# A change to a kernel

A Trainium2 kernel in raw Bass. Each change is traced through the code before it is run; then its result is given, and at the end why.

## The inputs

From the reference program:

~~~python
D_MODEL = 2048
BATCH = 1
SEQ = 256
DEPTH = 1
N_MEM = 256
NORM_EPS = 1e-6
NEG_INF = -1e30
A_HEADS = 12
A_KV_HEADS = 4
A_HEAD_DIM = 64
A_WIDTH = A_HEADS * A_HEAD_DIM
A_KV_WIDTH = A_KV_HEADS * A_HEAD_DIM
WINDOW = 128
BLOCK = 128
ROPE_THETA = 10000.0
R_HEADS = 12
R_HEAD_DIM = 64
R_WIDTH = R_HEADS * R_HEAD_DIM
DECAY_LORA = 64
ICLR_LORA = 64
N_DIR = 2
GN_EPS = 64e-5
R_SHIFT_WIDTH = 3 * R_WIDTH + N_DIR * DECAY_LORA + N_DIR * ICLR_LORA
X_HEADS = 4
X_HEAD_DIM = 128
X_WIDTH = X_HEADS * X_HEAD_DIM
N_BRANCH = 3
IN_WIDTH = (2 * A_WIDTH + 2 * A_KV_WIDTH + R_SHIFT_WIDTH + R_WIDTH
            + 2 * X_WIDTH + N_BRANCH * D_MODEL)
_first_inputs = first_inputs
_narrow_inputs = first_inputs
N_META = 16
POOL_WIDTH = D_MODEL
POOL_WINDOWS = (2, 4, 8, 16)
POOL_GROUPS = len(POOL_WINDOWS)
POOL_GROUP_DIM = POOL_WIDTH // POOL_GROUPS
LRU_WIDTH = D_MODEL
LRU_HEAD_DIM = 256
LRU_HEADS = LRU_WIDTH // LRU_HEAD_DIM
CONV_WIDTH = 4
LRU_C = 8.0
D_FF = 4 * D_MODEL
def setup_inputs(seed=0):
    out = dict(first_inputs(seed))
    for name, value in second_inputs(seed + 1).items():
        if name != "x":
            out[name + "_2"] = value
    for name, value in third_inputs(seed + 2).items():
        if name != "x":
            out[name + "_3"] = value
    return out
def setup_inputs(seed=0):
    import zlib
    import numpy as np
    out = dict(_drawn_inputs(seed))
    spreads = {}
    factors = {'meta_tokens_2': 8.0,
     'norm1_g_2': 8.0,
     'w_in_2': 3.139,
     'pool_w_2': 3.396,
     'pool_scale_2': 8.0,
     'conv_w_2': 64.0,
     'conv_b_2': 64.0,
     'gate_a_w_2': 64.0,
     'gate_a_b_2': 64.0,
     'gate_x_w_2': 64.0,
     'gate_x_b_2': 64.0,
     'lru_lambda_2': 64.0,
     'w_out_2': 3.13,
     'norm2_g_2': 64.0,
     'ln1_b_3': 2.698}
    for name, (base, spread) in spreads.items():
        noise = np.random.default_rng([zlib.crc32(name.encode()), seed]).standard_normal(out[name].shape)
        drawn = base * np.exp(spread * noise) if base else spread * noise
        out[name] = __import__('jax').numpy.asarray(drawn.astype(out[name].dtype))
    for name, factor in factors.items():
        out[name] = (out[name] * factor).astype(out[name].dtype)
    return out
~~~

## The kernel

This version passes the check below. Parts that the changes do not touch are left out, as marked.

~~~python
import numpy as np
import concourse.bass as bass
from concourse import mybir
from contextlib import ExitStack
P = 128
D = 2048
KT = D // P
T = 256
META = 16
TM = META + T
NB = T // P
HALF = KT // 2
UNIT = HALF * P
RING = 4
A_HEADS, A_KV, HD = 12, 4, 64
A_T = A_HEADS * HD // P
# ... lines 17 to 24 left out
N_BRANCH = 3
# ... lines 26 to 28 left out
CONV2 = 4
# ... lines 30 to 46 left out
FIRST = {}
# ... lines 48 to 53 left out
N_UNITS = 2 * (N_TILES + PAD)
# ... lines 55 to 76 left out
def constants():
# ... lines 78 to 88 left out
    half = HD // 2
# ... lines 90 to 114 left out
    def at(self, name, it=None):
        n = self.place[name] + 1
        return n if it is None else it * len(self.names) + n
    def done(self, ins, name):
        assert self.names[self.cursor % len(self.names)] == name, (name, self.names[self.cursor % len(self.names)])
        self.cursor += 1
        ins.then_inc(self.sem, 1)
def need(eng, steps, name, it=None):
    eng.wait_ge(steps.sem, steps.at(name, it))
class Tile:
    def __init__(self, first, t, loops=()):
        self.first, self.t, self.loops = first, t, tuple(loops)
    def sum(self, c, m):
        for reg, per in self.loops:
            c = reg * (per * m) + c
        return c
    def units(self, c):
        return self.sum(2 * (self.first + self.t) + c, 2)
    def local(self, m=1, c=0):
        return self.sum(m * self.t + c, m)
    def later(self):
        return Tile(self.first, self.t + RING // 2, self.loops)
    @property
    def parity(self):
        return (self.first + self.t) % 2
# ... lines 140 to 153 stand in the diff
        body(Tile(first, t, loops))
def build(nc, stream, consts, params, w2, a2, wgu, memT, xT, metaT, out):
    F, R = mybir.dt.float32, mybir.dt.float32r
# ... lines 157 to 159 left out
    with ctx:
# ... lines 161 to 166 left out
        def at(name, offset, shape, dtype=F):
            size = 4 * int(np.prod(shape[1:]))
            assert offset + size <= slab, (name, offset + size - slab)
            return nc.alloc_sbuf_tensor_at(name, list(shape), dtype, offset=base + offset)
# ... lines 171 to 178 left out
        lam_sb = at("lam_sb", 72 * K, [P, 6, 16])
        hw_sb = at("hw_sb", 72 * K + 384, [P, 24])
        RSTD = 72 * K + 512
        B = 74 * K
        banks = [ctx.enter_context(nc.psum_tensor(f"bank{b}", [P, 512], F)) for b in range(8)]
        def const(name):
            return cst[:, CCOL[name]:CCOL[name] + dict(CONSTS)[name]]
        def col(name, k):
# ... lines 187 to 206 stand in the diff
                                        ALU.subtract).then_inc(lo_ready, 1)
        def tile_done(eng, tile):
            eng.wait_ge(units_used, tile.units(2))
        def product(dst, moving, slot, j, kt, first, last, n=T):
# ... lines 211 to 215 left out
        def full_tile(pe, tile, moving, n=T, before=None):
            dst = banks[tile.parity][:, 0:n]
            for k in range(2):
                if before is not None:
                    before(k)
                pe.wait_ge(lo_ready, tile.units(k + 1))
                for j in range(HALF):
                    kt = HALF * k + j
# ... lines 224 to 230 stand in the diff
                elif entry is not None:
# ... lines 232 to 238 stand in the diff
            if hooks and not tile.loops and tile.t in hooks:
                hooks[tile.t]()
        in_cst, in_par, in_lora, in_res, in_meta, stored = (
            sem(n) for n in ("in_cst", "in_par", "in_lora", "in_res", "in_meta", "stored"))
        in_x, in_mem = ([sem(f"{n}{q}") for q in range(4)] for n in ("in_x", "in_mem"))
        class Norm:
# ... lines 245 to 251 left out
            def act_tile(self, act, kt):
                nc.scalar.activation(self.dst[:, kt, 0], self.src[:, kt], ACT.Identity, scale=col(self.g, kt)).then_inc(self.hi, 1)
            def dve_tile(self, v, kt, count):
                v.wait_ge(self.hi, count)
                nc.vector.scalar_tensor_tensor(self.dst[:, kt, 1], self.src[:, kt], col(self.g, kt),
                                               self.dst[:, kt, 0].bitcast(F), ALU.mult, ALU.subtract).then_inc(self.lo, 1)
# ... lines 258 to 270 left out
            def pe(self, pe):
                pe.wait_ge(self.sums, 2 * KT + 1)
                nc.tensor.matmul(banks[2][:, 0:self.n], const("ones"), self.acc[:], start=True, stop=True).then_inc(self.stat, 1)
            def act_root(self, act):
                act.wait_ge(self.stat, 1)
                nc.scalar.activation(self.std[:], banks[2][:, 0:self.n], ACT.Sqrt, bias=EPS, scale=1.0 / D).then_inc(self.rooted, 1)
            def dve_rstd(self, v):
                v.wait_ge(self.rooted, 1)
                nc.vector.reciprocal(self.rstd[:], self.std[:]).then_inc(self.known, 1)
                v.wait_ge(self.known, 1)
            def ready(self, pe, k):
                pe.wait_ge(self.lo, HALF * (k + 1))
        hx = at("hx", B, [P, KT, 2, T], R)
        sg = at("sg", B + 32 * K, [P, KT, T])
        pl = at("pl", B + 48 * K, [P, 14, T])
        rkv = at("rkv", B + 62 * K, [P, 20, T])
        mkv = at("mkv", B + 82 * K, [P, 8, T])
        Z = B + 90 * K
        mem_raw = at("mem_raw", B + 62 * K, [P, KT, T])
        mem_hl = at("mem_hl", Z, [P, KT, 2, T], R)
        x_raw = at("x_raw", B + 32 * K, [P, KT, T])
        x_norm = Norm("x_norm", x_raw, T, "norm_g", hx, B + 122 * K)
# ... lines 293 to 305 stand in the diff
            def body(tile):
                hooked(tile, hooks)
                tile_done(v, tile)
                if tile.loops or tile.t >= 2:
                    v.wait_ge(out_sem, tile.local(1, -1))
                nc.vector.tensor_tensor(tmp[:, tile.t % 2], banks[tile.parity][:, 0:T], rstd, ALU.mult).then_inc(pre_sem, 1)
                split_lo(v, tile.later())
            run_tiles(v, phase, 2, body)
        def act_func_phase(act, phase, tmp, pre_sem, dst, func, out_sem, hooks=None):
            def body(tile):
                split_hi(act, tile.later())
                hooked(tile, hooks)
                act.wait_ge(pre_sem, tile.local(1, 1))
                nc.scalar.activation(dst[:, tile.local()], tmp[:, tile.t % 2], func).then_inc(out_sem, 1)
            run_tiles(act, phase, 2, body)
        def act_split_phase(act, phase, hooks=None):
# ... lines 322 to 328 stand in the diff
        def dve_shift(v):
# ... lines 330 to 332 left out
            def body(tile):
# ... lines 334 to 340 stand in the diff
                nc.vector.scalar_tensor_tensor(s[:], s[:], 0.5, p[:, 1:T + 1], ALU.mult,
                                               ALU.subtract).then_inc(shift_step, 1)
# ... lines 343 to 348 stand in the diff
        tmp_at = at("tmp_at", Z, [P, 8, T])
# ... lines 350 to 386 left out
        def act_attn(act):
            need_sem = plain_out
            act.wait_ge(need_sem, COUNT["plain"])
# ... lines 390 to 403 left out
            for u in list(U_ALL) + [None]:
                if u is not None:
# ... lines 406 to 409 left out
                    for n in range(len(blocks)):
                        src = sc[u % 2][:, n] if u < A_T else sc_bank(u, 0)[:, T * n:T * n + T]
                        last = nc.scalar.activation(pr[u % 2][:, n], src, ACT.Exp, bias=ngm[:, u, n:n + 1],
                                                    scale=1.0 if u < A_T else P ** -0.5, accum_out=sm[:, u, n:n + 1])
# ... lines 414 to 978 left out
        def rnd(tile, c, m):
            return tile.loops[-1][0] * m + c if tile.loops else c
# ... lines 981 to 989 stand in the diff
                    nc.scalar.activation(gt[:, b], gpre[:, b], ACT.Sigmoid,
                                         bias=col("gate_b", rnd(tile, KT * b, 1))).then_inc(gate_out, 1)
# ... lines 992 to 997 stand in the diff
                m, b = rnd(tile, 0, 1), tile.t % 4
                tile_done(v, tile)
                if b < N_BRANCH:
                    nc.vector.tensor_tensor(gpre[:, b], banks[tile.parity][:, 0:T], x_norm.rstd[:], ALU.mult).then_inc(gate_pre, 1)
                    split_lo(v, tile.later())
                    return
                v.wait_ge(gate_out, rnd(tile, 3, 3))
# ... lines 1005 to 1017 stand in the diff
            def body(tile):
                b = tile.t % 4
                if b < N_BRANCH:
                    if b == 2 or tile.loops:
                        pe.wait_ge(gate_pre, rnd(tile, 1 if b == 2 else 0, 3))
                    full_tile(pe, tile, hx)
                    return
                if tile.loops:
                    pe.wait_ge(mg_step, rnd(tile, -2, 5))
                for k in range(2):
                    pe.wait_ge(lo_ready, tile.units(k + 1))
                    for j in range(HALF):
                        kt = HALF * k + j
                        n, (a, z) = next((n, s) for n, s in enumerate(SPANS) if s[0] <= kt < s[1])
                        last = product(banks[2 + n][:, 0:T], yhl, (2 * tile.parity + k) % RING, j, kt, kt == a, kt == z - 1)
                    last.then_inc(units_used, 1)
            run_tiles(pe, "merge1", 4, body)
        def dve_wout1(v):
            v.wait_ge(in_res, 16)
            v.wait_ge(in_meta, 16)
            def body(tile):
# ... lines 1039 to 1052 stand in the diff
        HL, PO = HP[:, :, 0], HP[:, :, 1]
        mg2 = at("mg2", B + 17 * K, [P, KT, 2, T], R)
        Z2 = B + 83 * K
        norm1 = Norm("norm1", X1, TM, "norm1_g", u1, B + 128 * K)
# ... lines 1057 to 1070 left out
        def bank_user(t):
# ... lines 1072 to 1074 left out
                    return POOL_T * OWN_ORDER[t][0] + OWN_ORDER[t][1]
# ... lines 1076 to 1085 stand in the diff
            v.wait_ge(gpool_out, KT)
            for tile, g, j, n in own_tiles("pool"):
                b, window = n % 2, POOL_WINDOWS[g]
                tile_done(v, tile)
                if j == OWN:
# ... lines 1091 to 1093 left out
                                                       ALU.mult, ALU.mult).then_inc(po_out, 1)
# ... lines 1095 to 1101 stand in the diff
                nc.vector.tensor_tensor(df[b][:], cs[b][:, META:], cs[b][:, META - window:TM - window], ALU.subtract).then_inc(vp_step, 1)
                v.wait_ge(vp_step, 3 * n + 2)
# ... lines 1104 to 1109 stand in the diff
                    user = bank_user(tile.t)
                    if user is None:
# ... lines 1112 to 1119 left out
                for k in range(2):
                    pe.wait_ge(lo_ready, tile.units(k + 1))
# ... lines 1122 to 1125 left out
                    last.then_inc(units_used, 1)
        LP = CONV2 - 1
        vl = [at(f"vl{b}", Z2 + 1216 * b, [P, TM + LP]) for b in range(2)]
        xa = at("xa", Z2 + 2432, [P, TM])
        xc = [at(f"xc{b}", Z2 + 2432 + 1088 * (1 + 4 * b), [P, 4, TM]) for b in range(2)]
        xchl = at("xchl", Z2 + 2432 + 1088 * 9, [P, 5, 2, TM], R)
        gr = at("gr", Z2 + 2432 + 1088 * 19, [P, 2, 2, 2, TM])
        av, tv, mv = (at(f"lru_{n}", Z2 + 2432 + 1088 * (27 + 4 * k), [P, 2, 2, TM]) for k, n in enumerate(("a", "t", "m")))
        hv = mv[:].rearrange("p k m t -> p (k m) t")
        vl_zero, vl_copied, conv_step, xc_hi, xc_lo, own_out, lru_gate = (
            sem(n) for n in ("vl_zero", "vl_copied", "conv_step", "xc_hi", "xc_lo", "own_out", "lru_gate"))
        lru_a = Steps(sem("lru_act"), ["tanh", "exp", "sqrt"])
        lru_v = Steps(sem("lru_dve"), ["one", "scan"])
# ... lines 1139 to 1153 stand in the diff
        def dve_lru_one(v, g):
            need(v, lru_a, "tanh", g)
            need(v, lru_o, "sq", g)
            lru_v.done(nc.vector.scalar_tensor_tensor(flat4(tv[:]), flat4(mv[:]), 1.0, flat4(tv[:]), ALU.add, ALU.mult), "one")
# ... lines 1158 to 1177 stand in the diff
        def act_lru(act):
# ... lines 1179 to 1194 stand in the diff
                    if o % 4 == 3:
                        act.wait_ge(units_used, tile.units(k + 1))
                    else:
                        act.wait_ge(own_out, 6 * g + 3 * k + o % 4 + 1)
                    nc.scalar.activation(gr[:, k, ax, m], banks[2 + o % 6][:, 0:TM], ACT.Sigmoid,
                                         bias=col("gate_x_b" if ax else "gate_a_b", c)).then_inc(lru_gate, 1)
                split_hi(act, tile.later())
        def dve_lru(v):
            v.wait_ge(d_lo, KT)
            for b in range(2):
                nc.vector.memset(vl[b][:], 0.0).then_inc(vl_zero, 1)
            v.wait_ge(vl_zero, 2)
            v.wait_ge(gelu_out, KT)
            for tile, g, j, n in own_tiles("lru"):
                if j == OWN:
                    split_lo(v, tile.later())
                    continue
# ... lines 1212 to 1218 stand in the diff
                    w = col("conv_w2", n + KT * (CONV2 - 1 - k))
                    if k == 0:
                        ins = nc.vector.tensor_scalar(xa[:], tap, w, col("conv_b2", n), ALU.mult, ALU.add)
                    else:
# ... lines 1223 to 1237 stand in the diff
                if j != OWN:
                    user = bank_user(tile.t)
                    if user is None:
# ... lines 1241 to 1245 left out
                pe.wait_ge(xc_lo, POOL_T * (g + 1))
                if g > 0:
                    pe.wait_ge(lru_gate, 8 * g)
                for k in range(2):
                    pe.wait_ge(lo_ready, tile.units(k + 1))
                    for jj in range(HALF):
                        o, kt = 4 * k + jj // 2, jj % 2
                        if o >= 6 and kt == 0:
                            pe.wait_ge(lru_gate, 8 * g + o - 5)
# ... lines 1255 to 1271 left out
        def dve_lam(v):
# ... lines 1273 to 1282 left out
            for k in TERMS[1:]:
                then(nc.vector.tensor_tensor(h, h, zz, ALU.mult), f"m{k}")
                then(nc.vector.tensor_scalar(h, h, 1.0 / k, None, ALU.add), f"h{k}")
            then(nc.vector.scalar_tensor_tensor(h, h, 2.0, z, ALU.mult, ALU.mult), "log")
            then(nc.vector.tensor_scalar(t, par[:, PCOL["lam"]:PCOL["lam"] + KT], -1.0, 0.0, ALU.mult, ALU.max), "neg")
            then(nc.vector.tensor_tensor(t, t, h, ALU.add), "sum")
            then(nc.vector.tensor_scalar(lam_sb[:, 1], t, 8.0, None, ALU.mult), "s8")
            then(nc.vector.tensor_scalar(lam_sb[:, 2], t, -8.0, None, ALU.mult), "n8")
        ZG = Z2 + 2432 + 1088 * 39
        glp = at("glp", ZG, [P, 2, T])
        sgt = [at(f"sgt{b}", ZG + (2 + b) * K, [P, T]) for b in range(2)]
        mt2 = [at(f"mt2{b}", Z2 + b * K, [P, T]) for b in range(2)]
# ... lines 1295 to 1301 stand in the diff
                    act.wait_ge(glru_step, tile.local(2, -3))
# ... lines 1303 to 1311 stand in the diff
                tile_done(v, tile)
# ... lines 1313 to 1330 stand in the diff
                tile_done(v, tile)
# ... lines 1332 to 1340 stand in the diff
                self.phase, self.x, self.moving, self.hid, self.scale = phase, x, moving, hidden, scale
                self.norm, self.norm_out = norm, norm_out
                self.r = [at(f"{phase}_r{b}", tmp + K * b, [P, T]) for b in range(2)]
                self.q = [at(f"{phase}_q{b}", tmp + K * (2 + b), [P, T]) for b in range(2)]
                self.relu, self.sq, self.hi, self.lo, self.out = (sem(f"{phase}_{n}") for n in ("relu", "sq", "hi", "lo", "out"))
            def groups(self, eng, up, down):
                def group(loops, g):
                    first = FIRST[self.phase] + (0 if loops else 2 * KT * g)
# ... lines 1349 to 1371 left out
            def is_group(g, n):
# ... lines 1373 to 1379 stand in the diff
                    act.wait_ge(self.relu, self.nth(tile, 1, g))
                    if not (self.is_group(g, 0) and self.early(tile, g)):
                        act.wait_ge(self.lo, self.nth(tile, -1, g))
# ... lines 1383 to 1393 stand in the diff
                    if self.is_group(g, 0):
                        hooked(tile, hooks)
# ... lines 1396 to 1401 left out
                    else:
# ... lines 1403 to 1420 stand in the diff
                    if self.is_group(g, 0) and self.early(tile, g) and entry is not None:
                        entry(tile.t)
# ... lines 1423 to 1426 left out
                    first = self.is_group(g, 0) and not tile.loops and tile.t == 0
# ... lines 1428 to 1430 left out
                def down(tile, g):
# ... lines 1432 to 1435 left out
                    def hidden_ready(k):
                        pe.wait_ge(self.lo, self.nth(tile, HALF * (k + 1) - tile.t, g))
# ... lines 1438 to 1465 left out
        def dve_conv3(v):
            nc.vector.memset(hp[:], 0.0).then_inc(hp_zero, 1)
            v.wait_ge(hp_zero, 1)
            def body(tile):
# ... lines 1470 to 1481 left out
                                                       ALU.mult, ALU.mult).then_inc(x3_out, 1)
# ... lines 1483 to 1489 stand in the diff
                        if k == 0:
                            ins = nc.vector.tensor_scalar(ca[:], tap, w, None, ALU.mult)
                        else:
                            v.wait_ge(c3_step, nth(k, 4))
                            ins = nc.vector.scalar_tensor_tensor(ca[:], tap, w, ca[:], ALU.mult, ALU.add)
# ... lines 1495 to 1500 stand in the diff
                    split_lo(v, tile.later())
            run_tiles(v, "conv3", 6, body)
        def pe_conv3(pe):
            def body(tile):
                kind, s, nth = conv_place(tile)
                first = not tile.loops and s == 0
                if kind == 2:
                    pe.wait_ge(c_out, nth(1))
                elif first:
                    pe.wait_ge(mlp2.out, KT * FF_GROUPS - 1 + kind)
                elif not first:
                    pe.wait_ge(ub_out, nth(-1 if kind == 0 else 0, 2))
                full_tile(pe, tile, xh3, T, (lambda k: final.ready(pe, k)) if first and kind == 0 else None)
                if first and kind == 0:
                    final.pe(pe)
# ... lines 1516 to 1708 left out
        class LayerNorm:
# ... lines 1710 to 1744 left out
            def pe(self, pe):
                for kt in range(KT):
                    last = nc.tensor.matmul(banks[2][:, 0:T], const("ones"), self.x[:, kt], start=kt == 0, stop=kt == KT - 1)
                self.p.done(last, "mean")
                for q in range(4):
                    need(pe, self.a, f"sq{q}")
                    for j in range(4):
                        last = nc.tensor.matmul(banks[3][:, 0:T], const("ones"), self.sq[:, q % 2, j], start=q + j == 0, stop=q + j == 6)
                    self.p.done(last, f"var{q}")
# ... lines 1754 to 1767 left out
            def ready(self, pe, k):
                need(pe, self.v, f"lo{2 * k + 1}")
# ... lines 1770 to 1776 left out
        def _(sp):
            for k in range(RING):
                sp.dma_start(raw[:, k], stream[k]).then_inc(raw_in[k], 16)
            rounds = N_UNITS // RING
# ... lines 1781 to 1810 left out
        def _(act):
# ... lines 1812 to 1814 left out
            act.dma_start(cst[:], consts).then_inc(in_cst, 16)
            for q in range(4):
                act.dma_start(mem_raw[:, 4 * q:4 * q + 4], memT[:, 4 * q:4 * q + 4]).then_inc(in_mem[q], 16)
# ... lines 1818 to 1825 stand in the diff
            for t in range(RING // 2):
                split_hi(act, Tile(0, t))
            act.wait_ge(in_par, 16)
            split_all(x_norm, in_x)
# ... lines 1830 to 1836 stand in the diff
            act_attn(act)
# ... lines 1838 to 1856 left out
            mlp3.act(act)
# ... lines 1858 to 1878 stand in the diff
            dve_kk(v)
# ... lines 1880 to 1896 left out
            mlp3.dve(v)
# ... lines 1898 to 1905 stand in the diff
            plain_phase(pe, "silu", hx, silu_pre, entry=lambda t: pe.wait_ge(shift_copied, COUNT["shift"] - 1 + t))
# ... lines 1907 to 1911 left out
            plain_phase(pe, "wout1", mg, wout1_out, before=lambda k: pe.wait_ge(mg_lo, HALF * (k + 1)),
                        entry=lambda t: pe.wait_ge(gate_pre, N_BRANCH * KT))
            plain_phase(pe, "gpool", u1, gpool_pre, before=lambda k: norm1.ready(pe, k), after=lambda: norm1.pe(pe),
                        entry=lambda t: pe.wait_ge(wout1_out, KT - 1 + t))
            plain_phase(pe, "gelu", u1, gelu_pre, entry=lambda t: pe.wait_ge(gpool_pre, KT - 1 + t))
            pe_pool(pe)
            pe_lru(pe)
            plain_phase(pe, "glru", u1, glru_pre, entry=lambda t: pe.wait_ge(vl_copied, KT))
            plain_phase(pe, "wout2", mg2, wout2_out, before=lambda k: pe.wait_ge(mg2_lo, HALF * (k + 1)),
                        entry=lambda t: pe.wait_ge(glru_pre, KT - 1 + t))
            mlp2.pe(pe, lambda k: norm2.ready(pe, k), lambda: norm2.pe(pe), lambda t: pe.wait_ge(wout2_out, KT - 1 + t))
# ... lines 1923 to 1937 left out
def stream_of(a):
# ... lines 1939 to 1942 left out
    aq, ak, av, ag, rs, rg, xq, xg, mg = np.split(w_in, np.cumsum([768, 256, 256, 768, 2560, 768, 512, 512]), axis=1)
# ... lines 1944 to 1961 left out
    parts = [full_tiles(np.concatenate([by_pairs(aq), ak, xq, av], 1)), full_tiles(a["x_w_kv"][0]), full_tiles(rs),
# ... lines 1963 to 2008 left out
~~~

## The check

Each version is built for the chip and then run in the instruction-level simulator with its race detector on. The run must end, and the outputs must be finite and agree with the reference within bounds. A version can fail by a data race, a semaphore race, a deadlock, NaN or inf, wrong values, a read of memory that it has not written, or a refusal by the build. The simulator fills memory that was never written with NaN and refuses most reads of bytes that still belong to an earlier tile.

## Change 1, to the kernel above

~~~diff
--- before.py
+++ after.py
@@ -140,14 +140,13 @@
     @property
     def start(self):
         return not self.loops and self.first + self.t < 2
-def run_tiles(eng, phase, per, body, loops=(), first=None, count=None, peel=True):
+def run_tiles(eng, phase, per, body, loops=(), first=None, count=None, peel=1):
     first = FIRST[phase] if first is None else first
     count = COUNT[phase] if count is None else count
     rounds = count // per
-    if peel:
-        for j in range(per):
-            body(Tile(first, j, loops))
-    with eng.Fori(1 if peel else 0, rounds) as i:
+    for j in range(per * peel):
+        body(Tile(first, j, loops))
+    with eng.Fori(peel, rounds) as i:
         for j in range(per):
             body(Tile(first, j, tuple(loops) + ((i, per),)))
     for t in range(rounds * per, count):
@@ -187,20 +186,20 @@
             return par[:, PCOL[name]:PCOL[name] + dict(PARAMS)[name]][:, bass.ds(k, 1)]
         raw_in = [sem(f"raw_in{k}") for k in range(RING)]
         hi_ready, lo_ready, units_used = sem("hi_ready"), sem("lo_ready"), sem("units_used")
-        def split_hi(act, tile):
+        def split_hi(act, tile, units=(0, 1)):
             if not tile.loops and tile.first + tile.t >= N_TILES + PAD:
                 return
-            for k in range(2):
+            for k in units:
                 slot = (2 * tile.parity + k) % RING
                 g = tile.first + tile.t
                 act.wait_ge(raw_in[slot], tile.sum(16 * (g // 2 + 1), 8))
                 if not tile.start:
                     act.wait_ge(units_used, tile.units(k + 1 - RING))
                 nc.scalar.activation(w_hi[:, slot], raw[:, slot], ACT.Copy).then_inc(hi_ready, 1)
-        def split_lo(v, tile):
+        def split_lo(v, tile, units=(0, 1)):
             if not tile.loops and tile.first + tile.t >= N_TILES + PAD:
                 return
-            for k in range(2):
+            for k in units:
                 slot = (2 * tile.parity + k) % RING
                 v.wait_ge(hi_ready, tile.units(k + 1))
                 nc.vector.tensor_tensor(w_lo[:, slot], raw[:, slot], w_hi[:, slot].bitcast(F),
@@ -224,7 +223,7 @@
                     last = product(dst, moving, (2 * tile.parity + k) % RING, j, kt,
                                    kt == 0, kt == KT - 1, n)
                 last.then_inc(units_used, 1)
-        def plain_phase(pe, phase, moving, bank_free, n=T, before=None, entry=None, after=None):
+        def plain_phase(pe, phase, moving, bank_free, n=T, before=None, entry=None, after=None, after_t=0):
             def body(tile):
                 if tile.loops or tile.t >= 2:
                     pe.wait_ge(bank_free, tile.local(1, -1))
@@ -232,7 +231,7 @@
                     entry(tile.t)
                 first = not tile.loops and tile.t == 0
                 full_tile(pe, tile, moving, n, before if first else None)
-                if first and after is not None:
+                if not tile.loops and tile.t == after_t and after is not None:
                     after()
             run_tiles(pe, phase, 2, body)
         def hooked(tile, hooks):
@@ -293,13 +292,14 @@
         mem_norm = Norm("mem_norm", mem_raw, T, "mem_norm_g", mem_hl, B + 126 * K, B + 129 * K)
         mem_out, plain_out, silu_out, silu_pre = (sem(n) for n in ("mem_out", "plain_out", "silu_out", "silu_pre"))
         sl = at("sl", B + 122 * K, [P, 2, T])
-        def dve_scaled_phase(v, phase, norm, dst, out_sem, hooks=None):
+        def dve_scaled_phase(v, phase, norm, dst, out_sem, hooks=None, late=None):
             rstd = norm.rstd[:, norm.n - T:]
             def body(tile):
                 hooked(tile, hooks)
                 tile_done(v, tile)
                 nc.vector.tensor_tensor(dst[:, tile.local()], banks[tile.parity][:, 0:T], rstd, ALU.mult).then_inc(out_sem, 1)
                 split_lo(v, tile.later())
+                hooked(tile, late)
             run_tiles(v, phase, 2, body)
         def dve_pre_phase(v, phase, norm, tmp, pre_sem, out_sem, hooks=None):
             rstd = norm.rstd[:, norm.n - T:]
@@ -322,7 +322,7 @@
             def body(tile):
                 split_hi(act, tile.later())
                 hooked(tile, hooks)
-            run_tiles(act, phase, 2, body, peel=hooks is not None)
+            run_tiles(act, phase, 2, body, peel=0 if hooks is None else 1)
         pad = [at(f"pad{b}", Z + b * 1088, [P, T + 2]) for b in range(2)]
         sh = [at(f"sh{b}", Z + 2176 + b * 1024, [P, T]) for b in range(2)]
         pads_zero, shift_copied, shift_step = sem("pads_zero"), sem("shift_copied"), sem("shift_step")
@@ -334,7 +334,6 @@
                 p, s = pad[tile.t % 2], sh[tile.t % 2]
                 tile_done(v, tile)
                 nc.vector.tensor_tensor(p[:, 1:T + 1], banks[tile.parity][:, 0:T], x_norm.rstd[:], ALU.mult).then_inc(shift_copied, 1)
-                split_lo(v, tile.later())
                 v.wait_ge(shift_copied, tile.local(1, 1))
                 nc.vector.tensor_tensor(s[:], p[:, 0:T], p[:, 2:T + 2], ALU.add).then_inc(shift_step, 1)
                 v.wait_ge(shift_step, tile.local(3, 1))
@@ -343,6 +342,7 @@
                 v.wait_ge(shift_step, tile.local(3, 2))
                 nc.vector.scalar_tensor_tensor(rkv[:, tile.local()], s[:], col("mu", tile.local()), p[:, 1:T + 1],
                                                ALU.mult, ALU.add).then_inc(shift_step, 1)
+                split_lo(v, tile.later())
             run_tiles(v, "shift", 2, body)
         sq_at = at("sq_at", Z, [P, 16, T])
         rs_at = at("rs_at", Z + 16 * K, [P, 16, T])
@@ -981,9 +981,9 @@
         def act_merge(act):
             def body(tile):
                 b = tile.t % 4
-                split_hi(act, tile.later())
                 m = rnd(tile, 0, 1)
                 if b < N_BRANCH:
+                    split_hi(act, tile.later())
                     act.wait_ge(gate_pre, rnd(tile, b + 1, 3))
                     if tile.loops and b == 0:
                         act.wait_ge(mg_step, rnd(tile, -2, 5))
@@ -992,6 +992,7 @@
                 else:
                     act.wait_ge(mg_step, rnd(tile, 5, 5))
                     nc.scalar.activation(mg[:, m, 0], mt_[:, 0], ACT.Copy).then_inc(mg_hi, 1)
+                    split_hi(act, tile.later())
             run_tiles(act, "merge1", 4, body)
         def dve_merge(v):
             def body(tile):
@@ -1005,13 +1006,13 @@
                 for b in range(N_BRANCH):
                     ins = nc.vector.tensor_tensor(mt_[:, b], banks[2 + b][:, 0:T], gt[:, b], ALU.mult)
                     ins.then_inc(mg_step, 1)
-                split_lo(v, tile.later())
                 v.wait_ge(mg_step, rnd(tile, 3, 5))
                 nc.vector.tensor_tensor(mt_[:, 0], mt_[:, 0], mt_[:, 1], ALU.add).then_inc(mg_step, 1)
                 v.wait_ge(mg_step, rnd(tile, 4, 5))
                 nc.vector.tensor_tensor(mt_[:, 0], mt_[:, 0], mt_[:, 2], ALU.add).then_inc(mg_step, 1)
                 v.wait_ge(mg_hi, rnd(tile, 1, 1))
                 nc.vector.tensor_tensor(mg[:, m, 1], mt_[:, 0], mg[:, m, 0].bitcast(F), ALU.subtract).then_inc(mg_lo, 1)
+                split_lo(v, tile.later())
             run_tiles(v, "merge1", 4, body)
         def pe_merge(pe):
             need(pe, gn_v, "lo3")
@@ -1039,14 +1040,14 @@
                 tile_done(v, tile)
                 m = tile.local()
                 nc.vector.tensor_tensor(X1[:, m, META:], banks[tile.parity][:, 0:T], x_res[:, m], ALU.add).then_inc(wout1_out, 1)
+                norm1.dve_tile(v, m, tile.local(1, 1))
                 split_lo(v, tile.later())
-                norm1.dve_tile(v, m, tile.local(1, 1))
             run_tiles(v, "wout1", 2, body)
         def act_norm_phase(act, phase, norm, x_out):
             def body(tile):
-                split_hi(act, tile.later())
                 act.wait_ge(x_out, tile.local(1, 1))
                 norm.act_tile(act, tile.local())
+                split_hi(act, tile.later())
             run_tiles(act, phase, 2, body)
         u1 = at("u1", B + 49 * K, [P, KT, 2, TM], R)
         HP = at("HP", B + 17 * K, [P, KT, 2, T])
@@ -1076,10 +1077,11 @@
             return None
         def act_pool(act):
             for tile, g, j, n in own_tiles("pool"):
-                split_hi(act, tile.later())
+                split_hi(act, tile.later(), (0,))
                 if j != OWN:
                     act.wait_ge(vp_step, 3 * n + 3)
                     nc.scalar.activation(dhl[:, n % 5, 0], dt[n % 2][:], ACT.Copy).then_inc(d_hi, 1)
+                split_hi(act, tile.later(), (1,))
         def dve_pool(v):
             nc.vector.memset(one272[:], 1.0).then_inc(ones_set, 1)
             v.wait_ge(ones_set, 1)
@@ -1095,7 +1097,6 @@
                     split_lo(v, tile.later())
                     continue
                 nc.vector.tensor_tensor(vp[b][:], banks[tile.parity][:, 0:TM], norm1.rstd[:], ALU.mult).then_inc(vp_copied, 1)
-                split_lo(v, tile.later())
                 v.wait_ge(vp_copied, n + 1)
                 nc.vector.tensor_tensor_scan(cs[b][:], one272[:], vp[b][:], 0.0, ALU.mult, ALU.add).then_inc(vp_step, 1)
                 v.wait_ge(vp_step, 3 * n + 1)
@@ -1104,6 +1105,7 @@
                 nc.vector.scalar_tensor_tensor(dt[b][:], df[b][:], 1.0 / window, vp[b][:, META:], ALU.mult, ALU.subtract).then_inc(vp_step, 1)
                 v.wait_ge(d_hi, n + 1)
                 nc.vector.tensor_tensor(dhl[:, n % 5, 1], dt[b][:], dhl[:, n % 5, 0].bitcast(F), ALU.subtract).then_inc(d_lo, 1)
+                split_lo(v, tile.later())
         def pe_pool(pe):
             for tile, g, j, n in own_tiles("pool"):
                 if j != OWN:
@@ -1139,15 +1141,18 @@
         lru_o = Steps(sem("lru_pool"), ["ix", "sq", "b", "out"])
         def flat4(ap):
             return ap.rearrange("p a b t -> p (a b t)")
-        def act_lru_decay(act, g):
+        def act_lru_decay(act, g, func, dst, scale, name):
+            for n in range(4):
+                s = lam_sb[:, scale, 4 * g + n:4 * g + n + 1]
+                last = nc.scalar.activation(dst[:, n // 2, n % 2], gr[:, n // 2, 0, n % 2], func, scale=s)
+            lru_a.done(last, name)
+        def act_lru_tanh(act, g):
+            act.wait_ge(lru_gate, 8 * (g + 1))
+            act_lru_decay(act, g, ACT.Tanh, tv, 1, "tanh")
+        def act_lru_exp(act, g):
             if g > 0:
                 need(act, lru_v, "scan", g - 1)
-            act.wait_ge(lru_gate, 8 * (g + 1))
-            for func, dst, scale, name in ((ACT.Tanh, tv, 1, "tanh"), (ACT.Exp, av, 2, "exp")):
-                for n in range(4):
-                    s = lam_sb[:, scale, 4 * g + n:4 * g + n + 1]
-                    last = nc.scalar.activation(dst[:, n // 2, n % 2], gr[:, n // 2, 0, n % 2], func, scale=s)
-                lru_a.done(last, name)
+            act_lru_decay(act, g, ACT.Exp, av, 2, "exp")
         def act_lru_root(act, g):
             need(act, lru_v, "one", g)
             lru_a.done(nc.scalar.activation(mv[:], tv[:], ACT.Sqrt), "sqrt")
@@ -1158,20 +1163,19 @@
         def dve_lru_scan(v, g):
             need(v, lru_o, "b", g)
             for n in range(4):
-                last = nc.vector.tensor_tensor_scan(hv[:, n], av[:, n // 2, n % 2], xc[g % 2][:, n], 0.0, ALU.mult, ALU.add)
+                last = nc.vector.tensor_tensor_scan(hv[:, n], av[:, n // 2, n % 2], gr[:, n // 2, 1, n % 2], 0.0, ALU.mult, ALU.add)
             lru_v.done(last, "scan")
         def pool_lru(pool):
             for g in range(4):
-                x = xc[g % 2][:].rearrange("p (k m) t -> p k (m t)", k=2)
+                x = gr[:, :, 1].rearrange("p k m t -> p k (m t)")
                 pool.wait_ge(lru_gate, 8 * (g + 1))
-                lru_o.done(nc.gpsimd.tensor_tensor(x, gr[:, :, 1].rearrange("p k m t -> p k (m t)"), x, ALU.mult), "ix")
+                lru_o.done(nc.gpsimd.tensor_tensor(x, x, xc[g % 2][:].rearrange("p (k m) t -> p k (m t)", k=2), ALU.mult), "ix")
                 need(pool, lru_a, "exp", g)
                 if g > 0:
                     need(pool, lru_o, "out", g - 1)
                 lru_o.done(nc.gpsimd.tensor_tensor(mv[:], av[:], av[:], ALU.mult), "sq")
                 need(pool, lru_a, "sqrt", g)
-                x = xc[g % 2][:].rearrange("p a t -> p (a t)")
-                lru_o.done(nc.gpsimd.tensor_tensor(x, flat4(mv[:]), x, ALU.mult), "b")
+                lru_o.done(nc.gpsimd.tensor_tensor(x, mv[:].rearrange("p k m t -> p k (m t)"), x, ALU.mult), "b")
                 need(pool, lru_v, "scan", g)
                 h = HL[:, 4 * g:4 * g + 4]
                 lru_o.done(nc.gpsimd.tensor_tensor(h, hv[:, :, META:], h, ALU.mult), "out")
@@ -1179,16 +1183,15 @@
             need_lam(act)
             for tile, g, j, n in own_tiles("lru"):
                 if j != OWN:
-                    split_hi(act, tile.later())
+                    split_hi(act, tile.later(), (0,))
                     act.wait_ge(conv_step, 4 * n + 4)
                     nc.scalar.activation(xchl[:, n % 5, 0], xc[g % 2][:, j], ACT.Copy).then_inc(xc_hi, 1)
-                    if g > 0 and j == 1:
-                        act_lru_decay(act, g - 1)
-                    if g > 0 and j == 2:
-                        act_lru_root(act, g - 1)
+                    split_hi(act, tile.later(), (1,))
+                    if g > 0 and j > 0:
+                        (act_lru_tanh, act_lru_exp, act_lru_root)[j - 1](act, g - 1)
                     continue
                 if g > 0:
-                    need(act, lru_o, "ix", g - 1)
+                    need(act, lru_v, "scan", g - 1)
                 for o in range(8):
                     k, ax, m = o // 4, o // 2 % 2, o % 2
                     c = 4 * g + 2 * k + m
@@ -1212,7 +1215,6 @@
                 row, x = vl[n % 2], xc[g % 2]
                 tile_done(v, tile)
                 nc.vector.tensor_tensor(row[:, LP:], banks[tile.parity][:, 0:TM], norm1.rstd[:], ALU.mult).then_inc(vl_copied, 1)
-                split_lo(v, tile.later())
                 v.wait_ge(vl_copied, n + 1)
                 for k in range(CONV2):
                     tap = row[:, LP - k:LP - k + TM]
@@ -1223,15 +1225,16 @@
                         v.wait_ge(conv_step, 4 * n + k)
                         dst = x[:, j] if k == CONV2 - 1 else xa[:]
                         if k == CONV2 - 1 and g >= 2:
-                            need(v, lru_v, "scan", g - 2)
+                            need(v, lru_o, "ix", g - 2)
                         ins = nc.vector.scalar_tensor_tensor(dst, tap, w, xa[:], ALU.mult, ALU.add)
                     ins.then_inc(conv_step, 1)
                 v.wait_ge(xc_hi, n + 1)
                 nc.vector.tensor_tensor(xchl[:, n % 5, 1], x[:, j], xchl[:, n % 5, 0].bitcast(F), ALU.subtract).then_inc(xc_lo, 1)
-                if g > 0 and j == 2:
+                split_lo(v, tile.later())
+                if g > 0 and j == 3:
                     dve_lru_one(v, g - 1)
-                if g > 0 and j == 3:
-                    dve_lru_scan(v, g - 1)
+                if g > 1 and j == 0:
+                    dve_lru_scan(v, g - 2)
         def pe_lru(pe):
             pe.wait_ge(po_out, KT)
             for tile, g, j, n in own_tiles("lru"):
@@ -1295,7 +1298,6 @@
         glru_pre, glru_out, glru_step, mg2_hi, mg2_lo = (sem(n) for n in ("glru_pre", "glru_out", "glru_step", "mg2_hi", "mg2_lo"))
         def act_glru(act):
             def body(tile):
-                split_hi(act, tile.later())
                 b = tile.t % 2
                 act.wait_ge(glru_pre, tile.local(1, 1))
                 if tile.loops or tile.t >= 2:
@@ -1303,9 +1305,10 @@
                 nc.scalar.activation(sgt[b][:], glp[:, b], ACT.Sigmoid).then_inc(glru_out, 1)
                 act.wait_ge(glru_step, tile.local(2, 2))
                 nc.scalar.activation(mg2[:, tile.local(), 0], mt2[b][:], ACT.Copy).then_inc(mg2_hi, 1)
-                if not tile.loops:
-                    (act_lru_decay if tile.t == 0 else act_lru_root)(act, 3)
-            run_tiles(act, "glru", 2, body)
+                split_hi(act, tile.later())
+                if not tile.loops and tile.t < 3:
+                    (act_lru_tanh, act_lru_exp, act_lru_root)[tile.t](act, 3)
+            run_tiles(act, "glru", 2, body, peel=2)
         def dve_glru(v):
             def body(tile):
                 b, m = tile.t % 2, tile.local()
@@ -1313,18 +1316,21 @@
                 if tile.loops or tile.t >= 2:
                     v.wait_ge(glru_out, tile.local(1, -1))
                 nc.vector.tensor_tensor(glp[:, b], banks[tile.parity][:, 0:T], norm1.rstd[:, META:], ALU.mult).then_inc(glru_pre, 1)
-                split_lo(v, tile.later())
                 v.wait_ge(glru_out, tile.local(1, 1))
                 nc.vector.tensor_tensor(mt2[b][:], HL[:, m], sgt[b][:], ALU.mult).then_inc(glru_step, 1)
                 v.wait_ge(glru_step, tile.local(2, 1))
                 nc.vector.tensor_tensor(mt2[b][:], mt2[b][:], PO[:, m], ALU.add).then_inc(glru_step, 1)
                 v.wait_ge(mg2_hi, tile.local(1, 1))
                 nc.vector.tensor_tensor(mg2[:, m, 1], mt2[b][:], mg2[:, m, 0].bitcast(F), ALU.subtract).then_inc(mg2_lo, 1)
-                if not tile.loops and tile.t == 1:
+                split_lo(v, tile.later())
+                if not tile.loops and tile.t == 0:
+                    dve_lru_scan(v, 2)
+                if not tile.loops and tile.t == 2:
                     dve_lru_one(v, 3)
+                if not tile.loops and tile.t == 3:
                     dve_lru_scan(v, 3)
                     need(v, lru_o, "out", 3)
-            run_tiles(v, "glru", 2, body)
+            run_tiles(v, "glru", 2, body, peel=2)
         wout2_out = sem("wout2_out")
         def dve_add_phase(v, phase, dst, scale, out_sem, norm=None):
             def body(tile):
@@ -1332,9 +1338,9 @@
                 m = tile.local()
                 nc.vector.scalar_tensor_tensor(dst[:, m], dst[:, m], scale, banks[tile.parity][:, 0:T],
                                                ALU.mult, ALU.add).then_inc(out_sem, 1)
-                split_lo(v, tile.later())
                 if norm is not None:
                     norm.dve_tile(v, m, tile.local(1, 1))
+                split_lo(v, tile.later())
             run_tiles(v, phase, 2, body)
         class Mlp:
             def __init__(self, phase, x, moving, hidden, tmp, scale, norm=None, norm_out=None):
@@ -1373,7 +1379,6 @@
                 return isinstance(g, int) and g == n
             def act(self, act, hooks=None):
                 def up(tile, g):
-                    split_hi(act, tile.later())
                     if self.is_group(g, 0):
                         hooked(tile, hooks)
                     b, m = tile.t % 2, self.place(tile, g)
@@ -1383,11 +1388,12 @@
                     nc.scalar.activation(self.q[b][:], self.r[b][:], ACT.Square).then_inc(self.sq, 1)
                     act.wait_ge(self.sq, self.nth(tile, 1, g))
                     nc.scalar.activation(self.hid[:, m, 0], self.q[b][:], ACT.Copy).then_inc(self.hi, 1)
+                    split_hi(act, tile.later())
                 def down(tile, g):
-                    split_hi(act, tile.later())
                     if self.norm_out is not None and self.is_group(g, FF_GROUPS - 1):
                         act.wait_ge(self.out, self.nth(tile, 1, g))
                         self.norm_out.act_tile(act, self.place(tile, g))
+                    split_hi(act, tile.later())
                 self.groups(act, up, down)
             def dve(self, v, hooks=None):
                 def up(tile, g):
@@ -1403,18 +1409,18 @@
                         ins = nc.vector.scalar_tensor_tensor(self.r[b][:], banks[tile.parity][:, 0:T], 0.0, self.norm.rstd[:],
                                                              ALU.max, ALU.mult)
                     ins.then_inc(self.relu, 1)
-                    split_lo(v, tile.later())
                     v.wait_ge(self.hi, self.nth(tile, 1, g))
                     nc.vector.tensor_tensor(self.hid[:, m, 1], self.q[b][:], self.hid[:, m, 0].bitcast(F),
                                             ALU.subtract).then_inc(self.lo, 1)
+                    split_lo(v, tile.later())
                 def down(tile, g):
                     tile_done(v, tile)
                     m = self.place(tile, g)
                     nc.vector.scalar_tensor_tensor(self.x[:, m], self.x[:, m], self.scale if self.is_group(g, 0) else 1.0,
                                                    banks[tile.parity][:, 0:T], ALU.mult, ALU.add).then_inc(self.out, 1)
-                    split_lo(v, tile.later())
                     if self.norm_out is not None and self.is_group(g, FF_GROUPS - 1):
                         self.norm_out.dve_tile(v, m, self.place(tile, g) + 1)
+                    split_lo(v, tile.later())
                 self.groups(v, up, down)
             def pe(self, pe, before, after=None, entry=None):
                 def up(tile, g):
@@ -1483,7 +1489,6 @@
                 elif kind == 1:
                     v.wait_ge(c_out, nth(1))
                     nc.vector.tensor_tensor(hp[:, 2:], banks[tile.parity][:, 0:T], cg[s % 2][:], ALU.mult).then_inc(ub_out, 1)
-                    split_lo(v, tile.later())
                     v.wait_ge(ub_out, nth(1, 2))
                     for k in range(CONV3):
                         tap, w = hp[:, 2 - k:2 - k + T], col("conv_w3", nth(C3_T * (CONV3 - 1 - k)))
@@ -1495,6 +1500,7 @@
                         ins.then_inc(c3_step, 1)
                     v.wait_ge(c3_step, nth(3, 4))
                     nc.vector.tensor_tensor(ca[:], ca[:], final.rstd[:], ALU.mult).then_inc(c3_step, 1)
+                    split_lo(v, tile.later())
                 else:
                     v.wait_ge(c3_step, nth(4, 4))
                     nc.vector.tensor_tensor(ym[:, nth()], banks[tile.parity][:, 0:T], ca[:], ALU.mult).then_inc(ub_out, 1)
@@ -1818,8 +1824,8 @@
             act.dma_start(w2_sb[:], w2).then_inc(in_lora, 16)
             act.dma_start(a2_sb[:], a2).then_inc(in_lora, 16)
             act.dma_start(wgu_sb[:], wgu).then_inc(in_lora, 16)
-            def split_all(norm, parts):
-                for kt in range(KT):
+            def split_all(norm, parts, half=(0, 1)):
+                for kt in range(HALF * half[0], HALF * (half[-1] + 1)):
                     if kt % 4 == 0:
                         act.wait_ge(parts[kt // 4], 16)
                     norm.act_tile(act, kt)
@@ -1830,7 +1836,8 @@
             def after_plain0():
                 x_norm.act_root(act)
                 act_lam(act)
-            act_split_phase(act, "plain", {0: after_plain0, 1: lambda: split_all(mem_norm, in_mem)})
+                split_all(mem_norm, in_mem, (0,))
+            act_split_phase(act, "plain", {0: after_plain0, 1: lambda: split_all(mem_norm, in_mem, (1,))})
             act_split_phase(act, "mem_kv", {0: lambda: mem_norm.act_root(act)})
             act_split_phase(act, "shift")
             act_func_phase(act, "silu", sl, silu_pre, sg, ACT.Silu, silu_out)
@@ -1858,21 +1865,16 @@
             ln2.act(act)
         @block.vector
         def _(v):
-            def split_all(norm):
-                for kt in range(KT):
+            def split_all(norm, half=(0, 1)):
+                for kt in range(HALF * half[0], HALF * (half[-1] + 1)):
                     norm.dve_tile(v, kt, kt + 1)
             for t in range(RING // 2):
                 split_lo(v, Tile(0, t))
             v.wait_ge(in_par, 16)
             split_all(x_norm)
-            def after_plain0():
-                x_norm.dve_rstd(v)
-            def after_plain1():
-                split_all(mem_norm)
-                v.wait_ge(in_cst, 16)
-                dve_lam(v)
-            dve_scaled_phase(v, "plain", x_norm, pl, plain_out, {0: after_plain0, 1: after_plain1})
-            dve_scaled_phase(v, "mem_kv", mem_norm, mkv, mem_out, {0: lambda: mem_norm.dve_rstd(v)})
+            dve_scaled_phase(v, "plain", x_norm, pl, plain_out, {0: lambda: x_norm.dve_rstd(v)},
+                             {0: lambda: split_all(mem_norm, (0,)), 1: lambda: split_all(mem_norm, (1,))})
+            dve_scaled_phase(v, "mem_kv", mem_norm, mkv, mem_out, {0: lambda: mem_norm.dve_rstd(v)}, {1: lambda: dve_lam(v)})
             dve_shift(v)
             dve_pre_phase(v, "silu", x_norm, sl, silu_pre, silu_out)
             dve_attn(v)
@@ -1898,8 +1900,10 @@
             ln2.dve(v)
         @block.tensor
         def _(pe):
-            pe.wait_ge(in_cst, 16)
-            plain_phase(pe, "plain", hx, plain_out, before=lambda k: x_norm.ready(pe, k), after=lambda: x_norm.pe(pe))
+            def x_stat():
+                pe.wait_ge(in_cst, 16)
+                x_norm.pe(pe)
+            plain_phase(pe, "plain", hx, plain_out, before=lambda k: x_norm.ready(pe, k), after=x_stat, after_t=1)
             plain_phase(pe, "mem_kv", mem_hl, mem_out, before=lambda k: mem_norm.ready(pe, k), after=lambda: mem_norm.pe(pe),
                         entry=lambda t: pe.wait_ge(plain_out, COUNT["plain"] - 1 + t))
             plain_phase(pe, "shift", hx, shift_copied, entry=lambda t: pe.wait_ge(mem_out, COUNT["mem_kv"] - 1 + t))
~~~

### Trace

1. Hunks, in the diff's order.
- `run_tiles`: `peel` becomes a count of peeled rounds, and the loop is `Fori(peel, rounds)`.
- `split_hi`/`split_lo`: take a `units` subset (slots of `w_hi`, `w_lo`; `hi_ready`, `lo_ready`).
- `plain_phase`: gains `after_t`. `dve_scaled_phase`: gains `late`. `act_split_phase`: integer peel.
- Shift, merge, wout1, `act_norm_phase`, pool, `dve_lru`, glru, `dve_add_phase`, `Mlp` and conv3: the splits move later in the body.
- LRU: `act_lru_decay` is split into tanh and exp; the products go to `gr[:, :, 1]` instead of `xc`; waits on `lru_v`/`lru_o` change; scans move to (g, 0) for group g-2 and to glru tiles 0 and 3.
- glru: `peel=2`.
- Start: `mem_norm` is split in halves, `dve_lam` moves to mem_kv, and `x_norm.pe` runs after plain tile 1. The Vector wait on `in_cst` goes.

2. `run_tiles` by hand. With peel 2, per 2, count 16 the peeled tiles are 0..3 and the loop runs i = 2..7, so t = 4..15. `tile.local(1, -1)` at t = 2 is 1 and in the first loop trip, i = 2, j = 0, is 3. With peel 0 the loop starts at 0 as it did. The indices agree.

3. Plain tile 0: can moving `x_norm.pe` behind tile 1 hang it? Vector sits in `dve_rstd` (wait `rooted`), Scalar in `act_root` (wait `stat`), and PE must finish tiles 0 and 1. Both tiles were split before the phase (`for t in range(RING // 2)`), they use banks 0 and 1, and `bank_free` is waited only for t >= 2. PE therefore reaches `x_stat` without Vector, and the chain runs on. Scalar then issues `mem_norm` tiles 0..7, which Vector's `late` hook 0 waits for; hook 1 handles 8..15. No cycle here.

4. Does Vector lose its order against the `cst` load? `v.wait_ge(in_cst, 16)` is gone, but PE waits `in_cst`, then its matmul increments `stat`, Scalar waits that and increments `rooted`, and `dve_rstd` waits `rooted`. The load is ordered before all later Vector work. `dve_lam` reads `par`, covered by `in_par`; its left-out lines are not judged.

5. Later splits: could a split two tiles ahead be held behind work that needs it? In shift, wout1, merge, Mlp and conv3 the work on tile t needs PE tile t only, whose weights were split at t-2. In merge b = 3, Scalar waits `mg_step` 5 and Vector then waits `mg_hi`; neither needs the split being delayed. In Mlp up, Vector waits `hi`, which Scalar now increments before its `split_hi`. These close on program order per engine and the two-tile lead.

6. Pool halves: `split_hi(act, tile.later(), (0,))` waits `units_used` at the first unit of the present tile, which PE reaches from weights already split. Unit 1 follows after `d_hi`. `hi_ready` still rises in unit order, 0 then 1, matching `tile.units(k + 1)` in `split_lo`.

7. LRU operands. Pool now writes `gr[:, :, 1]` = ix, then b; the scan reads `gr[:, n // 2, 1, n % 2]` after `need(v, lru_o, "b", g)`. `xc` is last read for the group by "ix", so the conv wait `need(v, lru_o, "ix", g - 2)` suits the rewrite. These operands are all in SBUF, which GpSimd may use. Since the next gates overwrite `gr`, Scalar at an own tile now has `need(act, lru_v, "scan", g - 1)`. That orders memory; is the scan always reachable by then?

8. The Vector increments of `lru_v`, names ["one", "scan"], in issue order:
- (1, 3): one of group 0, value 1.
- (2, 0): scan 0, value 2.
- (2, 3): one 1, value 3.
- (3, 0): scan 1, value 4.
- (3, 3): one 2, value 5.
- glru tile 0: scan 2, value 6.
- glru tile 2: one 3, value 7; glru tile 3: scan 3, value 8.
The alternation fits the `done` assertion, so the builder's name check is content.

9. Scalar's own tiles. `at("scan", it)` is `it * 2 + 2`. Own 0 waits for nothing. Own 1 waits value 2, own 2 waits value 4, own 3 waits value 6. Whether own 1 stands before or after tile (2, 0) depends on `own_tiles`, whose lines are left out. If after, own 1 and own 2 can pass; if before, own 1 already hangs.

10. Own 3 does not depend on that order. It is inside `act_lru`, which runs before `act_glru` in Scalar's stream: Scalar's group-3 tanh, exp and root stand in `act_glru` and need the group-3 gates. Value 6 is incremented only by `dve_lru_scan(v, 2)` in `dve_glru`, at tile 0, after
`v.wait_ge(glru_out, tile.local(1, 1))`
that is, `glru_out` >= 1. That increment is the Sigmoid in `act_glru`, later in Scalar's own stream. Scalar waits on Vector at 6, Vector on Scalar's later instruction.

11. Is there an escape by another path to value 6? In `dve_lru` the scan runs only under `if g > 1 and j == 0`, with g at most 3, giving scan 0 and scan 1. The own branch of Vector is `split_lo(v, tile.later())` and `continue`. For own 3 that `split_lo` waits `hi_ready` of the tile two ahead, which Scalar supplies by `split_hi(act, tile.later())` at the end of own 3, after the blocked wait; so Vector is held even before glru. PE is held too: in own 3 it waits `lru_gate` at 8 * 3 + 6 - 5 = 25, the first own 3 Sigmoid, also behind the wait. The former text waited `"ix", g - 1`, done by Pool once `lru_gate` reached 24, with no Vector step in it. The cycle is closed and no timing can break it.

12. Could a race or a build error come first? tanh for group g-1 now starts without the scan wait, yet `tv` was last read by Scalar's own Sqrt of the group before, and the Trainium skill says the ScalarE queue is strict FIFO, so tanh's wait on `lru_gate`, for Sigmoids that Scalar issues after that Sqrt, covers it. Operand shapes in Pool agree: [P, 2, 2*TM] on each side. No new PSUM bank use appears.

13. glru on its own: tanh, exp and root of group 3 at tiles 0, 1, 2 and one/scan at 2, 3 would line up with `need(act, lru_v, "scan", 2)` in exp at tile 1, had the stream arrived there.

14. Weighing: the start-up reordering and the moved splits close; the LRU chain holds a certain cycle at the own tile of group 3 at the latest, between Scalar's wait for scan 2 and Vector's glru tile 0. The forecast is that the run stops in a deadlock in the recurrent phase, with no earlier fault found in the printed lines.

Verdict before the run: it deadlocks (chance of passing: 4 in 100).

### Result

The version deadlocked.

~~~text
DeadlockException: Deadlock detected!
simulate(): machine quiescent with 43 timeline(s) still parked — deadlock:
  core 0 I-12367: parked on SemWait { wait: SyncWait { sync_type: semaphore, id: 184, ant_name: Some("lru_gate"), wait_mode: sem_ge_imm, wait_value: Some(25), wait_reg: None }, receive_overhead_ns: 29 }
  core 0 I-17247: parked on SemWait { wait: SyncWait { sync_type: semaphore, id: 105, ant_name: Some("lo_ready"), wait_mode: sem_ge_reg, wait_value: None, wait_reg: Some("SP_tmp_292") }, receive_overhead_ns: 0 }
  core 0 I-2150: parked on SemWait { wait: SyncWait { sync_type: semaphore, id: 186, ant_name: Some("lru_dve"), wait_mode: sem_ge_imm, wait_value: Some(6), wait_reg: None }, receive_overhead_ns: 4 }
  core 0 I-5600: parked on SemWait { wait: SyncWait { sync_type: semaphore, id: 104, ant_name: Some("hi_ready"), wait_mode: sem_ge_imm, wait_value: Some(423), wait_reg: None }, receive_overhead_ns: 7 }
  core 0 I-5602: parked on Dev
~~~

## Trying a fix

Steps 10 and 11 found this. Scalar's wait for `lru_dve` 6 is scan 2; PE stands at `lru_gate` 25, Vector likely at `hi_ready` 423. Scan 2 must precede `split_lo` in Vector's own tile 3; moving it there keeps the new schedule.

~~~diff
--- before.py
+++ after.py
@@ -1211,4 +1211,6 @@
             for tile, g, j, n in own_tiles("lru"):
                 if j == OWN:
+                    if g == 3:
+                        dve_lru_scan(v, 2)
                     split_lo(v, tile.later())
                     continue
@@ -1324,6 +1326,4 @@
                 nc.vector.tensor_tensor(mg2[:, m, 1], mt2[b][:], mg2[:, m, 0].bitcast(F), ALU.subtract).then_inc(mg2_lo, 1)
                 split_lo(v, tile.later())
-                if not tile.loops and tile.t == 0:
-                    dve_lru_scan(v, 2)
                 if not tile.loops and tile.t == 2:
                     dve_lru_one(v, 3)
~~~

Scan 2 needs Pool's "b" of group 2, fed by Scalar's root at (3, 3) and Vector's "one" there, all before Scalar's own 3. Value 6 then rises without a later Scalar step. The names still alternate, and glru keeps "one" 3 and scan 3 as values 7 and 8. No memory is added. The risk is a second fault in glru or in the moved splits behind it, which the stopped run never reached; the printed waits there close. Chance of passing: 86 in 100.

The patched version passed the check.

The run confirms that the order ends and the outputs agree; it was not run on a chip. The patch cures the fault: scan 2 is issued ahead of any step that needs Scalar's own tile 3. "Keeps the new schedule" is too wide: scan 2 leaves glru tile 0 and stands before that own tile's `split_lo`, which gives up the late place of this one scan. The rest of the change stays. The try took the place of tile (3, 3) before own tile 3 from the left-out `own_tiles`; the patched build bears it out, since `done` would refuse scan 2 issued before "one" of group 2.

## Why change 1 failed

The rule comes from the code: each engine takes its own stream in order, and a wait is lost when an increment that it needs sits behind it, directly or through another engine. Before the change, scan 2 stood at tile (3, 3) of `dve_lru`, ahead of own 3, and own 3 waited for "ix" of group 2, not for scan 2.

A chip would hang too: the debugging page of the Trainium skill lists unsatisfiable semaphore waits as a cause (not run).

The trace in hindsight. Step 10 decided it, with step 11 closing the other routes.

Step 11 is false in one clause: "with no Vector step in it". Pool runs its groups in order, so "ix" of group 2 stands behind `need(pool, lru_v, "scan", g)` of group 1. The former text was free because its scan 1 was issued at tile (2, 3) of `dve_lru`, before own 3.

Step 9 left the place of own 1 open, on the left-out `own_tiles`; a park at 6, not 2 or 4, settles that own 1 and own 2 passed. Step 10 took Scalar's order of `act_lru` before `act_glru` from left-out lines; the result agrees. The deadlock alone did not test steps 4, 12 and 13 to the end; the patched version, which keeps those lines, passed with the race detector on.

To carry over. When a wait is changed to another event, or the step that makes the event is moved, take each group, the last one too: find where the increment is now issued and whether it, or anything before it there, needs a step that stands behind the wait, directly or through another engine.
